# A change to a kernel

A Trainium2 kernel in raw Bass. Each change is traced through the code before it is run; then its result is given, and at the end why.

## The inputs

From the reference program:

~~~python
D_MODEL = 1024
BATCH = 1
SEQ = 512
DEPTH = 2
N_MIXERS = 2
SSM_GROUP = 16
SSM_GROUPS = D_MODEL // SSM_GROUP
SSM_STATE = 64
DT_MIN = 1e-3
DT_MAX = 1e-1
SSM_C_STD = 0.5
SB_HEADS = 16
SB_HEAD_DIM = D_MODEL // SB_HEADS
Q_BLOCK = 128
FFN_HIDDEN = -(-8 * D_MODEL // (3 * 256)) * 256
DEEPNORM_ALPHA = (2 * DEPTH) ** 0.25
DEEPNORM_BETA = (8 * DEPTH) ** -0.25
LN_EPS = 1e-5
N_SSM_LAYERS = (DEPTH + 1) // 2
N_SB_LAYERS = DEPTH // 2
A_GROUPS = 8
A_GROUP_DIM = 64
A_WIDTH = A_GROUPS * A_GROUP_DIM
A_CHUNK = 128
B_HEADS = 8
B_HEAD_DIM = 64
B_WIDTH = B_HEADS * B_HEAD_DIM
B_BRANCHES = ((128, 1), (512, 4), (2048, 16))
B_BLOCK = 128
C_HEADS = 4
C_DK = 128
C_DV = 256
C_GATE_RANK = 16
C_TAU = 16.0
C_CHUNK = 64
D_FF = 2816
CONV_W = 3
EPS = 1e-6
NEG = -1e30
N_EVEN = (DEPTH + 1) // 2
N_ODD = DEPTH // 2
EVEN_IN = 2 * A_WIDTH + 3 * B_WIDTH
ODD_IN = 2 * C_HEADS * C_DK + 2 * C_HEADS * C_DV + C_GATE_RANK
_drawn_inputs = setup_inputs
def setup_inputs(seed=0):
    out = dict(first_inputs(seed))
    for name, value in second_inputs(seed + 1).items():
        if name != "x":
            out[name + "_2"] = value
    return out
def setup_inputs(seed=0):
    import zlib
    import numpy as np
    out = dict(_drawn_inputs(seed))
    spreads = {}
    factors = {'ssm_a_re': 8.0,
     'ev_a_ln_g_2': 3.069,
     'ev_a_ln_b_2': 8.0,
     'ev_q_g_2': 8.0,
     'ev_k_g_2': 8.0,
     'ffn_conv_b_2': 6.837}
    for name, (base, spread) in spreads.items():
        noise = np.random.default_rng([zlib.crc32(name.encode()), seed]).standard_normal(out[name].shape)
        drawn = base * np.exp(spread * noise) if base else spread * noise
        out[name] = __import__('jax').numpy.asarray(drawn.astype(out[name].dtype))
    for name, factor in factors.items():
        out[name] = (out[name] * factor).astype(out[name].dtype)
    return out
~~~

## The kernel

This version passes the check below. Parts that the changes do not touch are left out, as marked.

~~~python
import math
from contextlib import ExitStack
import concourse.bass as bass
from concourse import mybir
ALU = mybir.AluOpType
ACT = mybir.ActivationFunctionType
AX = mybir.AxisListType
F32 = mybir.dt.float32
F32R = mybir.dt.float32r
I32 = mybir.dt.int32
P = 128
SEQ = 512
D = 1024
DC = D // P
TT = SEQ // P
FFN = 2816
FC = FFN // P
# ... lines 18 to 41 left out
TILE = 2048
# ... lines 43 to 70 left out
def build_blocks(nc, t, out):
    ST = plan_stages()
    run = list(ST)
    with ExitStack() as ctx:
# ... lines 75 to 92 left out
        bank = [psum[:, i, :] for i in range(8)]
# ... lines 94 to 96 left out
        wlo, _ = new("w_lo", [P, 2, TILE], F32R)
        xhi, xhi_at = new("x_hi", [P, DC, SEQ], F32R)
        xlo, _ = new("x_lo", [P, DC, SEQ], F32R)
        res, res_at = new("residual", [P, DC, SEQ])
        hhi, hid_at = new("hidden_hi", [P, FC, SEQ], F32R)
        hlo, _ = new("hidden_lo", [P, FC, SEQ], F32R)
        tmp_a, tmp_at = new("tmp_a", [P, 2, SEQ])
        tmp_b, _ = new("tmp_b", [P, 2, SEQ])
        tmp_c, _ = new("tmp_c", [P, 2, SEQ])
        sq, _ = new("squares", [P, 2, SEQ])
        ident, _ = new("ident", [P, P])
        ones_mean, _ = new("ones_mean", [P, P])
        ones, _ = new("ones", [P, P])
        eps_ln, _ = new("eps_ln", [P, 1])
        eps_rms, _ = new("eps_rms", [P, 1])
        one_col, _ = new("one_col", [P, 1])
        pool_pad, _ = new("pool_pad", [P, 1])
        marks, _ = new("marks", [P, 16])
        NROW = 12 * DC
        CROW = (TAPS + 1) * FC
        SROW = 8
        prm, _ = new("params", [P, NROW + 2 * CROW + SROW])
# ... lines 119 to 128 left out
        d_bc, _ = new("d_rows", [P, 512])
# ... lines 130 to 170 left out
        after, _ = new("mask_after", [P, P])
        up_to, _ = new("mask_up_to", [P, P])
        ident_r, _ = new("ident_rounded", [P, P], F32R)
        not_past, _ = new("not_past", [P, P], F32R)
# ... lines 175 to 200 left out
        head_mean, _ = new("head_mean", [P, P])
# ... lines 202 to 222 left out
        chunk_mask, _ = new("chunk_mask", [P, P])
# ... lines 224 to 242 left out
        x_ready, x_permuted = sem("x_ready"), sem("x_permuted")
        ln_sums, ln_xc, ln_sq, ln_sq_used, ln_n, ln_a, ln_hi = (
            sem(n) for n in "ln_sums ln_xc ln_sq ln_sq_used ln_n ln_a ln_hi".split())
# ... lines 246 to 270 left out
        def linker(eng, s):
            count = [0]
            def link(ins):
                count[0] += 1
                ins.then_inc(s, 1)
                eng.wait_ge(s, count[0])
# ... lines 277 to 317 left out
        def _(sp):
# ... lines 319 to 330 left out
            for hf in range(2):
                sp.dma_start(d_bc[hf * 64:hf * 64 + 64, :],
                             t["ssm_d"][:, hf * 512:hf * 512 + 512].to_broadcast([64, 512])).then_inc(ld_d, 16)
# ... lines 334 to 370 left out
        def _(pool):
            link = linker(pool, pool_link)
            link(nc.gpsimd.memset(ident[:, :], 0.0))
            nc.gpsimd.affine_select(out=ident[:, :], in_=ident[:, :], compare_op=ALU.not_equal, fill=1.0, base=0,
                                    pattern=[[-1, P]], channel_multiplier=1).then_inc(consts, 1)
            link(nc.gpsimd.memset(after[:, :], 1.0))
            nc.gpsimd.affine_select(out=after[:, :], in_=after[:, :], compare_op=ALU.is_gt, fill=0.0, base=0,
                                    pattern=[[1, P]], channel_multiplier=-1).then_inc(consts, 1)
            link(nc.gpsimd.memset(up_to[:, :], 1.0))
            nc.gpsimd.affine_select(out=up_to[:, :], in_=up_to[:, :], compare_op=ALU.is_ge, fill=0.0, base=0,
                                    pattern=[[-1, P]], channel_multiplier=1).then_inc(consts, 1)
            pool.wait_ge(mask_ones, 1)
            nc.gpsimd.affine_select(out=chunk_mask[:, :], in_=chunk_mask[:, :], compare_op=ALU.is_ge, fill=0.0, base=0,
                                    pattern=[[1, P]], channel_multiplier=-1).then_inc(consts, 1)
            nc.gpsimd.memset(toe[:, :, :, :, :], 0.0).then_inc(toe_zero, 1)
            pool.wait_ge(c_copied, 16)
            pool.wait_ge(lam_ready, 1)
            pool.wait_ge(tr_u, 8)
            shape = [P, 4, LAGS, GH]
            def still():
                nc.gpsimd.tensor_tensor(pool_pad[:, :], one_col[:, :], one_col[:, :], ALU.mult)
            with pool.Fori(0, PAIRS // 4) as i:
                js = bass.ds(i * 4, 4)
                l4, neg4 = ([x[:, ri, :, js].rearrange("p k j -> p j k").unsqueeze(3).to_broadcast(shape) for ri in range(2)]
                            for x in (lam, lam_neg))
                c4 = [ct[:, ri, js, :].unsqueeze(2).to_broadcast(shape) for ri in range(2)]
                wr, wi = w_re[:, js, :, :], w_im[:, js, :, :]
                nc.gpsimd.tensor_tensor(wr, c4[0], l4[0], ALU.mult).then_inc(pool_link, 1)
                nc.gpsimd.tensor_tensor(w_tmp[:, :, :, :], c4[1], neg4[1], ALU.mult).then_inc(pool_link, 1)
                nc.gpsimd.tensor_tensor(wi, c4[0], neg4[1], ALU.mult).then_inc(pool_link, 1)
                pool.wait_ge(pool_link, i * 5 + 6)
                still()
                nc.gpsimd.tensor_tensor(wr, wr, w_tmp[:, :, :, :], ALU.add).then_inc(pool_link, 1)
                pool.wait_ge(pool_link, i * 5 + 7)
                still()
                nc.gpsimd.tensor_tensor(w_tmp[:, :, :, :], c4[1], neg4[0], ALU.mult).then_inc(pool_link, 1)
                pool.wait_ge(pool_link, i * 5 + 8)
                still()
                nc.gpsimd.tensor_tensor(wi, wi, w_tmp[:, :, :, :], ALU.add).then_inc(w_ready, 1)
                pool.wait_ge(w_ready, i + 1)
            pool.wait_ge(toe_zero, 1)
            pool.wait_ge(k_copied, 4)
            for s in range(TOE_POOL, TAU):
                toeplitz_rows(pool, s, toe_last)
            pool.wait_ge(tr_x, 8)
            pool.wait_ge(tr_u, 8)
            pool.wait_ge(ld_d, 32)
            nc.gpsimd.tensor_tensor(xnat[:, :, :], xnat[:, :, :], d_bc[:, :].unsqueeze(1).to_broadcast([P, TAU, 512]),
                                    ALU.mult).then_inc(xd_ready, 1)
            sum_link = linker(pool, acc_link)
            def split_last(n):
                st = ST[norm_stage[n]]
                pool.wait_ge(whi_done, (st.it0 + st.iters) * 2 + 2)
                sum_link(nc.gpsimd.tensor_tensor(wlo[:, 1, :], wst[:, 1, :], whi[:, 1, :].bitcast(F32), ALU.subtract))
            def deviation_sums(n):
                pool.wait_ge(evac_done, chunk_done(n, 1))
                sum_link(nc.gpsimd.tensor_tensor(acc, res[:, 0, :], res[:, 1, :], ALU.add))
                pool.wait_ge(shift_done, n + 1)
                for c in range(1, DC - 1):
                    if c < 4:
                        pool.wait_ge(ln_shifted, n * DC + c + 1)
                    else:
                        pool.wait_ge(evac_done, chunk_done(n, c))
                    sum_link(nc.gpsimd.tensor_tensor(acc, res[:, 0, :] if c == 1 else acc, res[:, c, :], ALU.add))
# ... lines 435 to 440 stand in the diff
                    chunk = res[:, c, :]
                    sum_link(nc.gpsimd.tensor_tensor(acc if c == 0 else acc_sq, chunk, chunk, ALU.mult))
                    if c > 0:
                        sum_link(nc.gpsimd.tensor_tensor(acc, acc, acc_sq, ALU.add))
                split_last(n)
            deviation_sums(0)
            deviation_sums(1)
            pool.wait_ge(consts, 4)
            pool.wait_ge(x_ready, 2 * DC + 1)
            nc.gpsimd.memset(neg_ones[:, :], -1.0).then_inc(neg_ready, 1)
            nc.gpsimd.tensor_scalar(neg_up_to[:, :], up_to[:, :], -1.0, 0.0, ALU.mult, ALU.add).then_inc(neg_ready, 1)
            deviation_sums(2)
            deviation_sums(3)
            pool.wait_ge(part_done, ST["down1"].part1)
            pool.dma_start(ws_st[:, :, :], t["ev_a_ws_2"][0].rearrange("g t s -> t g s")).then_inc(ld_even, 16)
            for gi in range(2):
                pool.dma_start(mix_bias[gi * 64:gi * 64 + 64, :, :],
                               t["ev_a_bs_2"][0].rearrange("(c g) t -> g c t", g=2)[gi:gi + 1].to_broadcast([64, 4, P])).then_inc(ld_even, 16)
            for n, name in enumerate(("ev_a_ln_g_2", "ev_a_ln_b_2")):
                pool.dma_start(gv_gb[:, n, :], t[name].to_broadcast([P, 512])).then_inc(ld_even, 16)
            pool.wait_ge(x_ready, 5 * DC)
            nc.gpsimd.memset(resid4[:, :, :], 0.0).then_inc(s4_ready, 1)
            pool.wait_ge(s4_ready, 1)
            for n, m in enumerate((4, 16)):
                nc.gpsimd.affine_select(out=resid4[:, n, :].rearrange("p (a b) -> p a b", b=m),
                                        in_=resid4[:, n, :].rearrange("p (a b) -> p a b", b=m),
                                        compare_op=ALU.not_equal, fill=1.0, base=0, pattern=[[0, P // m], [-1, m]],
                                        channel_multiplier=1).then_inc(s4_ready, 1)
            pool.wait_ge(ws_copied, 2)
            for g in range(8):
                nc.gpsimd.affine_select(out=ws_t[:, g, :], in_=ws_t[:, g, :], compare_op=ALU.is_ge, fill=0.0, base=0,
                                        pattern=[[1, P]], channel_multiplier=-1).then_inc(ws_ready, 1)
            for n in range(TT):
                pool.wait_ge(gv_scaled, n + 1)
                nc.gpsimd.tensor_tensor(gv_t[:, n, :], gv_t[:, n, :], gv_gb[:, 0, :], ALU.mult).then_inc(gv_gained, 1)
                pool.wait_ge(gv_gained, n + 1)
                nc.gpsimd.tensor_tensor(gv_t[:, n, :], gv_t[:, n, :], gv_gb[:, 1, :], ALU.add).then_inc(vn_ready, 1)
            pool.wait_ge(evac_done, ST["ev_vb"].evac1)
            for p in range(4):
                if p >= 2:
                    pool.wait_ge(pv_done, 2 * p - 1)
                nc.gpsimd.tensor_copy(vb_pair[:, p % 2, :, :], vb_t[:, :, p * P:(p + 1) * P]).then_inc(vb_staged, 1)
            pool.wait_ge(gm_copied, 4)
            for c in range(4):
                nc.gpsimd.tensor_copy(xhi[:, c, :], u_f[:, c, :]).then_inc(gm_hi, 1)
                pool.wait_ge(gm_hi, c + 1)
                nc.gpsimd.tensor_tensor(xlo[:, c, :], u_f[:, c, :], xhi[:, c, :].bitcast(F32), ALU.subtract).then_inc(gm_ready, 1)
            square_sums(5)
            square_sums(6)
            pool.wait_ge(part_done, ST["cdown0"].part1)
            pool.wait_ge(x_ready, 7 * DC)
            nc.gpsimd.memset(wga[:, :, :], 0.0).then_inc(wga_zero, 1)
            pool.wait_ge(wga_zero, 1)
            pool.dma_start(wga[:, :, 0:GATE_RANK], t["od_w_in_2"][0].rearrange("(k p) n -> p k n", p=P)[:, :, 3072:3088])\
                .then_inc(ld_odd, 16)
            pool.dma_start(wa2[:, :], t["od_w_a2_2"][0]).then_inc(ld_odd, 16)
            pool.wait_ge(ld_odd, 32)
            nc.gpsimd.tensor_copy(wga_hi[:, :, :], wga[:, :, :]).then_inc(wga_hi_s, 1)
            pool.wait_ge(wga_hi_s, 1)
            nc.gpsimd.tensor_tensor(wga_lo[:, :, :], wga[:, :, :], wga_hi[:, :, :].bitcast(F32), ALU.subtract).then_inc(wga_ready, 1)
            square_sums(7)
        @block.tensor
        def _(pe):
            pe.wait_ge(consts, 1)
# ... lines 505 to 631 left out
                    nc.tensor.matmul(dst, hi, xh[:, k0 + k, :], start=(start and k == 0), stop=False)
                    nc.tensor.matmul(dst, hi, xl[:, k0 + k, :], start=False, stop=False)
                    mm = nc.tensor.matmul(dst, lo, xh[:, k0 + k, :], start=False, stop=(stop and k == kn - 1))
                return mm
            def feature_stage(name, xh, xl, ready, shift_of=None, before=None):
                st = ST[name]
                def bank_free(i, b):
                    if st.evacs == 2:
                        pe.wait_ge(evac_done, i * 2 + (st.evac0 + b % 2 - 1))
                    else:
                        pe.wait_ge(evac_done, i * 4 + (st.evac0 + b - 3))
                pe.wait_ge(evac_done, st.evac0)
                def units4(i, between=None):
                    pe.wait_ge(wlo_done, i * 2 + (st.it0 * 2 + 1))
                    wh, wl = tile_view(whi, name, 0), tile_view(wlo, name, 0)
                    for k in range(DC):
                        if between is not None:
                            between(k)
                        pe.wait_ge(*ready(k))
                        for u in range(2):
                            if k == 0:
                                bank_free(i, u)
                            hi, lo = wh[:, k, u * P:(u + 1) * P], wl[:, k, u * P:(u + 1) * P]
                            nc.tensor.matmul(bank[u], hi, xh[:, k, :], start=(k == 0), stop=False)
                            nc.tensor.matmul(bank[u], hi, xl[:, k, :], start=False, stop=False)
                            mm = nc.tensor.matmul(bank[u], lo, xh[:, k, :], start=False, stop=(k == DC - 1))
                            if k == DC - 1:
                                mm.then_inc(part_done, 1)
                    pe.wait_ge(wlo_done, i * 2 + (st.it0 * 2 + 2))
                    for u in range(2):
                        bank_free(i, 2 + u)
                        products(bank[2 + u], name, 1, u * P, DC, xh, xl, 0, True, True).then_inc(part_done, 1)
                if shift_of is None:
                    with pe.Fori(0, st.iters) as i:
                        units4(i)
                else:
                    units4(0, before)
                    shift(shift_of)
                    units4(1)
            def down_stage(name, shift_of=None):
                st = ST[name]
                pe.wait_ge(evac_done, st.evac0)
                def units2(i):
                    for u in range(2):
                        pe.wait_ge(evac_done, i * 2 + (st.evac0 + u - 1))
                        for half in range(2):
                            pe.wait_ge(hid_ready, st.pair0 - (1 - half) * DOWN_K)
                            pe.wait_ge(wlo_done, i * 4 + ((st.it0 + u) * 2 + half + 1))
                            mm = products(bank[u][:, :], name, half, 0, DOWN_K, hhi, hlo, half * DOWN_K, half == 0, half == 1)
                            mm.then_inc(part_done, 1)
                pairs = st.iters // 2
                if shift_of is None:
                    with pe.Fori(0, pairs) as i:
                        units2(i)
                else:
                    with pe.Fori(0, pairs // 2) as i:
                        units2(i)
                    shift(shift_of)
                    with pe.Fori(0, pairs // 2) as i:
                        units2(i + pairs // 2)
            def shift(n):
                pe.wait_ge(acc_link, acc_count(n - 1) + 1)
                nc.tensor.matmul(bank[4], ones[:, :], acc[:, :], start=True, stop=True).then_inc(shift_done, 1)
            def mean_square(n, c, first, last):
# ... lines 696 to 701 stand in the diff
                        mean_square(n, c, c == 0, c == DC - 1)
                    return
                pe.wait_ge(acc_link, acc_count(n - 1) + 13)
# ... lines 705 to 716 stand in the diff
                def units8(i, between):
                    for half in range(2):
                        pe.wait_ge(wlo_done, i * 2 + (st.it0 * 2 + half + 1))
                        wh, wl = tile_view(whi, name, half), tile_view(wlo, name, half)
                        for n in range(TT):
                            pe.wait_ge(evac_done, i * 8 + (st.evac0 + 4 * half + n - 7))
                            dst = bank[4 * half + n][:, 0:256]
                            for k in range(DC):
                                hi, lo = xh[:, k, n * P:(n + 1) * P], xl[:, k, n * P:(n + 1) * P]
                                nc.tensor.matmul(dst, hi, wh[:, k, :], start=(k == 0), stop=False)
                                nc.tensor.matmul(dst, hi, wl[:, k, :], start=False, stop=False)
                                mm = nc.tensor.matmul(dst, lo, wh[:, k, :], start=False, stop=(k == DC - 1))
                            mm.then_inc(part_done, 1)
                            if between is not None and half == 1 and n == 0:
                                between()
                if early is None:
                    with pe.Fori(0, st.iters) as i:
                        units8(i, None)
                else:
                    for i in range(st.iters):
                        units8(i, early if i == st.iters - 1 else None)
            def stick_scores(h):
                if h == 0:
                    pe.wait_ge(evac_done, ST["v"].evac1 - 4)
                    pe.wait_ge(mask_rounded, 1)
                elif h == 1:
                    pe.wait_ge(evac_done, ST["v"].evac1 - 1)
                else:
                    pe.wait_ge(w_done, 2 * (h - 2) + 1)
                half = slice((h % 2) * 64, (h % 2) * 64 + 64)
                flat = psum[:, 4 * (h % 2):4 * (h % 2) + 3, :].rearrange("p b n -> p (b n)")
                nc.tensor.matmul(flat[:, 0:SEQ].rearrange("p (j q) -> p j q", j=TT), ident_r[:, :],
                                 not_past[:, :].unsqueeze(1).to_broadcast([P, TT, P]), start=True, stop=False,
                                 skip_group_check=True)
                for j in range(TT):
                    own = slice(j * P, (j + 1) * P)
                    mm = nc.tensor.matmul(flat[:, own], k_f[half, h // 2, own], q_f[half, h // 2, own], start=False,
                                          stop=True, skip_group_check=True)
                mm.then_inc(z_done, 1)
                if h >= 2:
                    pe.wait_ge(w_done, 2 * (h - 2) + 2)
                for j in (0, 2, 1):
                    mm = nc.tensor.matmul(flat[:, REST[j]:REST[j] + SEQ - (j + 1) * P], k_f[half, h // 2, j * P:(j + 1) * P],
                                          q_f[half, h // 2, (j + 1) * P:SEQ], start=(j != 2), stop=True,
                                          skip_group_check=True)
                mm.then_inc(z_done, 1)
            def stick_sums(h):
                flat = psum[:, 4 * (h % 2):4 * (h % 2) + 3, :].rearrange("p b n -> p (b n)")
                sp = stick[h % 6]
                pe.wait_ge(sp_done, 2 * h + 1)
                nc.tensor.matmul(flat[:, 0:SEQ], neg_up_to[:, :], sp[:, 0:SEQ], start=False, stop=True, skip_group_check=True)
                pe.wait_ge(sp_done, 2 * h + 2)
                for j in range(TT - 1):
                    mm = nc.tensor.matmul(flat[:, REST[j]:REST[j] + P], neg_ones[:, :], sp[:, (j + 1) * P:(j + 2) * P],
                                          start=False, stop=True, skip_group_check=True)
                mm.then_inc(cs_done, 1)
                for c0, c1 in ((512, 1024), (1024, STICK)):
                    nc.tensor.matmul(flat[:, c0:c1], neg_up_to[:, :], sp[:, c0:c1], start=False, stop=True,
                                     skip_group_check=True)
                pe.wait_ge(sums_done, 3 * h + 3)
                for to, c0, c1 in ((REST[1] + P, 2 * P, 3 * P), (REST[0] + P, 0, 2 * P)):
                    mm = nc.tensor.matmul(flat[:, to:to + c1 - c0], neg_ones[:, :], drop_sum[:, h % 2, c0:c1], start=False,
                                          stop=True, skip_group_check=True)
# ... lines 780 to 888 left out
            def gate_low():
                pe.wait_ge(wga_ready, 1)
                for k in range(DC):
                    nc.tensor.matmul(bank[4], wga_hi[:, k, :], xhi[:, k, :], start=(k == 0), stop=False)
                    nc.tensor.matmul(bank[4], wga_hi[:, k, :], xlo[:, k, :], start=False, stop=False)
                    mm = nc.tensor.matmul(bank[4], wga_lo[:, k, :], xhi[:, k, :], start=False, stop=(k == DC - 1))
# ... lines 895 to 958 left out
            for name in run:
                if name == "glu":
                    feature_stage(name, hhi, hlo, lambda k: (hid_ready, (k % 4) * 2 + k // 4 + 1))
                elif name == "ssm_out":
                    feature_stage(name, hhi[:, DC:2 * DC, :], hlo[:, DC:2 * DC, :], lambda k: (hid_ready, DC + k + 1), 0)
                    norm(0)
                elif name == "gu0":
                    feature_stage(name, xhi, xlo, lambda k: (x_ready, 1 * DC + k + 1))
# ... lines 967 to 969 left out
                elif name == "q":
                    feature_stage(name, xhi, xlo, lambda k: (x_ready, 2 * DC + k + 1))
                elif name == "k":
                    feature_stage(name, xhi, xlo, lambda k: (x_ready, 2 * DC + k + 1))
                elif name == "v":
                    token_stage(name, xhi, xlo, lambda: stick_scores(0))
                    stick_attention()
                elif name == "w_o":
                    feature_stage(name, hhi, hlo, lambda k: (o_ready, k + 2), 2, last_mix)
                    norm(2)
                elif name == "gu1":
                    feature_stage(name, xhi, xlo, lambda k: (x_ready, 3 * DC + k + 1))
# ... lines 982 to 985 left out
                elif name == "ev_u":
                    feature_stage(name, xhi, xlo, lambda k: (x_ready, 4 * DC + k + 1))
                elif name == "ev_v":
                    token_stage(name, xhi, xlo)
                    even_tables()
                elif name == "ev_qk":
                    feature_stage(name, xhi, xlo, lambda k: (x_ready, 4 * DC + k + 1))
                    gated_mlp()
                elif name == "ev_vb":
                    pe.wait_ge(qk_ln, 8)
                    pe.wait_ge(gm_copied, 4)
                    token_stage(name, xhi, xlo)
                    dilated_attention()
                elif name == "ev_out":
                    feature_stage(name, xhi, xlo, lambda k: (gm_ready, k + 1) if k < 4 else (b_ready, k - 4 + 2))
                    norm(5)
                elif name in ("conv0", "conv1"):
                    chunks0 = (5 if name == "conv0" else 7) * DC
                    feature_stage(name, xhi, xlo, lambda k: (x_ready, chunks0 + k + 1))
                elif name in ("cdown0", "cdown1"):
# ... lines 1006 to 1008 left out
                    else:
                        pe.wait_ge(evac_done, ST[name].evac1)
                        for n in range(TT):
                            for c in range(DC):
                                mm = nc.tensor.transpose(bank[2 * n + c // 4][:, (c % 4) * P:(c % 4 + 1) * P],
                                                         res[:, c, n * P:(n + 1) * P], ident[:, :])
                                if c % 4 == 3:
                                    mm.then_inc(tr_out, 1)
                elif name == "od_q":
                    feature_stage(name, xhi, xlo, lambda k: (x_ready, 6 * DC + k + 1))
                    gate_low()
                elif name == "od_k":
                    feature_stage(name, xhi, xlo, lambda k: (x_ready, 6 * DC + k + 1))
                    gate_up()
                elif name == "od_v":
                    pe.wait_ge(la_lin, GLA_HEADS)
                    token_stage(name, xhi, xlo)
                elif name == "od_r":
                    feature_stage(name, xhi, xlo, lambda k: (x_ready, 6 * DC + k + 1))
                    linear_attention()
                elif name == "od_out":
                    feature_stage(name, xhi, xlo, lambda k: (go_ready, k + 1))
                    norm(7)
        @block.scalar
        def _(act):
# ... lines 1034 to 1125 left out
            def layer_norm(n, affine):
# ... lines 1127 to 1132 left out
                for c in range(DC + 1):
                    if c < DC:
                        act.wait_ge(ln_n, n * DC + c + 1)
                        g, b = (prm[:, col + c:col + c + 1] for col in affine)
                        if n < 3:
                            nc.scalar.activation(xhi[:, c, :], res[:, c, :], ACT.Identity, bias=b, scale=g).then_inc(ln_hi, 1)
                        nc.scalar.activation(res[:, c, :], res[:, c, :], ACT.Identity, bias=b, scale=g).then_inc(ln_a, 1)
                    if n == 3 and c > 0:
                        act.wait_ge(ln_a, n * DC + c)
                        if c > 2:
                            act.wait_ge(ln_sq_used, c - 2)
                        nc.scalar.activation(sq[:, (c - 1) % 2, :], res[:, c - 1, :], ACT.Square).then_inc(ln_sq, 1)
            def rms_norm(n):
                if n > 4:
# ... lines 1147 to 1149 left out
                    nc.scalar.activation(sq[:, 0, :], res[:, DC - 1, :], ACT.Square).then_inc(ln_sq, 1)
# ... lines 1151 to 1154 left out
                for c in range(DC):
                    act.wait_ge(rms_t, (n - 4) * DC + c + 1)
                    nc.scalar.copy(xhi[:, c, :], tmp_c[:, c % 2, :]).then_inc(ln_hi, 1)
# ... lines 1158 to 1195 left out
            def feature_stage(name, func, dst):
                st = ST[name]
                def body(i, split_next):
                    for half in range(2):
                        for u in range(2):
                            n = 2 * half + u
                            act.wait_ge(part_done, i * 4 + (st.part0 + n + 1))
                            nc.scalar.activation(dst[:, bass.ds(i * 4 + n, 1), :], bank[n].unsqueeze(1), func).then_inc(evac_done, 1)
# ... lines 1204 to 1414 left out
        def _(dve):
# ... lines 1416 to 1432 left out
            V.tensor_copy(ident_r[:, :], ident[:, :])
            V.tensor_scalar(not_past[:, :], after[:, :], -1.0, 2.0 ** 100, ALU.add, ALU.mult).then_inc(mask_rounded, 1)
            dve.wait_ge(ld_a, 48)
            V.tensor_copy(a_st[:, 2, :].rearrange("j (g p) -> j g p", g=2),
                          dt_st[:, :].unsqueeze(2).to_broadcast([PAIRS, 2, GP])).then_inc(a_rows, 1)
# ... lines 1438 to 1481 left out
            def cmul(o, a, b, tmp):
# ... lines 1483 to 1486 left out
                tt(o[0], o[0], tmp[0], ALU.subtract)
# ... lines 1488 to 1490 left out
            def power(k, n):
                return [lam[:, ri, k:k + 1, :].to_broadcast([P, n, PAIRS]) for ri in range(2)]
# ... lines 1493 to 1496 left out
            V.tensor_copy(ll[:, 0, :, :], lam[:, 0, TAU:TAU + 1, :].to_broadcast([P, 2, PAIRS]))
# ... lines 1498 to 1511 left out
            tt(s(14), s(14), s(15), ALU.subtract)
            tt(s(17), s(14), s(12), ALU.mult)
            cmul([bb[:, ri, 0:GH, :] for ri in range(2)], [bt[:, ri, :, :] for ri in range(2)],
                 [s(16 + ri).unsqueeze(1).to_broadcast([P, GH, PAIRS]) for ri in range(2)],
                 [l_tmp[:, ri, :, :] for ri in range(2)])
            link(V.tensor_copy(bb[:, :, GH:2 * GH, :], bb[:, :, 0:GH, :]))
            V.memset(marks[:, 11:12], 0.0).then_inc(x_ready, DC)
            shape = [P, 4, TAU, GH]
            with dve.Fori(0, 4) as i:
                for buf in range(2):
                    n = i * 2 + buf
                    js = bass.ds(i * 8 + buf * 4, 4)
                    lv = [lam_rev[:, ri, :, js].rearrange("p k j -> p j k").unsqueeze(3).to_broadcast(shape)
                          for ri in range(2)]
                    bv = [bb[:, ri, 0:GH, js].rearrange("p h j -> p j h").unsqueeze(2).to_broadcast(shape) for ri in range(2)]
# ... lines 1527 to 1533 left out
                    V.tensor_tensor(o[0], o[0], v_tmp[:, 0], ALU.subtract)
# ... lines 1535 to 1540 left out
            for n in (1, 2, 4):
                cmul(decay_power(n, n), decay_power(0, n), [x.to_broadcast([P, n, PAIRS]) for x in decay_power(n - 1, 1)],
# ... lines 1543 to 1548 left out
            def advance(to, of, power, n, m):
                flat = [P, n, m, 2 * PAIRS]
                prod = s_tmp[:, 0:n * m * 2 * PAIRS].rearrange("p (g t x) -> p g t x", g=n, t=m)
                for k in range(2):
                    scan(V.tensor_tensor(prod, power[k].to_broadcast(flat), of.to_broadcast(flat), ALU.mult))
# ... lines 1554 to 1559 left out
            def power(t0, n):
                return [seg_pow[:, k, t0:t0 + n, :, :].rearrange("p t r j -> p t (r j)").unsqueeze(1) for k in range(2)]
# ... lines 1562 to 1571 left out
            def put_gelu(n):
                f = (n % 2) * 4 + n // 2
                dve.wait_ge(gelu_done, n + 1)
                V.tensor_copy(hhi[:, f, :], y_gelu[:, n % 4, :]).then_inc(zhi_done, 1)
                dve.wait_ge(zhi_done, n + 1)
                V.tensor_tensor(hlo[:, f, :], y_gelu[:, n % 4, :], hhi[:, f, :].bitcast(F32), ALU.subtract).then_inc(hid_ready, 1)
# ... lines 1578 to 1581 left out
            def split(it, half):
                dve.wait_ge(whi_done, it * 2 + half + 1)
                V.tensor_tensor(wlo[:, half, :], wst[:, half, :], whi[:, half, :].bitcast(F32),
                                ALU.subtract).then_inc(wlo_done, 1)
# ... lines 1586 to 1600 left out
            def put_hidden(src, m, count):
                V.tensor_copy(hhi[:, bass.ds(m, 1), :], src).then_inc(zhi_done, 1)
                dve.wait_ge(zhi_done, count)
                V.tensor_tensor(hlo[:, bass.ds(m, 1), :], src, hhi[:, bass.ds(m, 1), :].bitcast(F32),
                                ALU.subtract).then_inc(hid_ready, 1)
# ... lines 1606 to 1617 left out
            def residual(bank_, m, n):
                here = res[:, bass.ds(m, 1), :]
                if n == 0 and m < 4:
                    V.scalar_tensor_tensor(here, x_f[:, m:m + 1, :], ALPHA, bank_.unsqueeze(1), ALU.mult, ALU.add).then_inc(evac_done, 1)
                elif n is None or n > 4:
                    V.tensor_tensor(here, here, bank_.unsqueeze(1), ALU.add).then_inc(evac_done, 1)
                else:
                    V.scalar_tensor_tensor(here, here, ALPHA, bank_.unsqueeze(1), ALU.mult, ALU.add).then_inc(evac_done, 1)
            def square(n, c):
                if c < 4:
                    dve.wait_ge(ln_shifted, n * DC + c + 1)
                else:
                    dve.wait_ge(evac_done, chunk_done(n, c))
                if c == DC - 1:
                    dve.wait_ge(acc_link, acc_count(n - 1) + 3)
                V.tensor_tensor(dev_slot[c], res[:, c, :], res[:, c, :], ALU.mult).then_inc(dev_sq, 1)
            def shift(n):
                dve.wait_ge(shift_done, n + 1)
                dve.wait_ge(evac_done, chunk_done(n, 3))
                for c in range(DC):
                    before = x_f[:, c, :] if n == 0 and c >= 4 else res[:, c, :]
                    V.scalar_tensor_tensor(res[:, c, :], bank[4], -1.0 / (2 * P * (1.0 if c < 4 else ALPHA)), before,
                                           ALU.mult, ALU.add).then_inc(ln_shifted, 1)
                    if 1 <= c <= 4:
                        square(n, c - 1)
            def out_stage(name, n):
                st = ST[name]
                if 0 < n < 4:
                    for c in range(DC):
                        link(V.tensor_tensor(res[:, c, :], xhi[:, c, :].bitcast(F32), xlo[:, c, :].bitcast(F32), ALU.add))
                for c in range(DC):
                    dve.wait_ge(part_done, st.part0 + c + 1)
                    if n < 4 and c >= 4:
                        dve.wait_ge(ln_shifted, n * DC + c + 1)
                    residual(bank[c % 4], c, n)
                    if n < 4 and c >= 4:
                        square(n, c)
                    if n < 4 and c == 3:
                        shift(n)
                    if c % 2 == 1 and c < DC - 1:
                        split(st.it0 + 1 + c // 4, c % 4 // 2)
            def down_stage(name, n=None):
                st = ST[name]
                def unit(i, u, ahead, late=False):
                    split(i + (st.it0 + u + 1), 0)
                    dve.wait_ge(part_done, i * 2 + (st.part0 + 2 * u + 2))
                    if late:
                        dve.wait_ge(ln_shifted, n * DC + i + u + 1)
                    residual(bank[u], i + u, n)
                    if late:
                        square(n, i + u)
                    if ahead:
                        split(i + (st.it0 + u + 1), 1)
                looped = st.iters // 2 if n is not None and n < 4 else st.iters - 2
                with dve.Fori(0, looped // 2) as i:
                    for u in range(2):
                        unit(i * 2, u, True)
                if n is not None and n < 4:
                    shift(n)
                    for c in range(looped, DC):
                        unit(c - c % 2, c % 2, c < DC - 1, True)
                elif n is not None:
                    for u in range(2):
                        unit(looped, u, u == 0)
                else:
                    unit(looped, 0, True)
                    dve.wait_ge(part_done, st.part1)
                    residual(bank[1], DC - 1, n)
            def pass_split(n):
                dve.wait_ge(acc_link, acc_count(n))
                V.memset(marks[:, 15:16], 0.0).then_inc(wlo_done, 1)
            def norm(n):
                dve.wait_ge(ln_m2, n + 1)
                dve.wait_ge(ln_sums, 2 * n + 2)
# ... lines 1692 to 1713 stand in the diff
                    for half in range(2):
                        for u in range(2):
                            n = 2 * half + u
                            dve.wait_ge(part_done, i * 4 + (st.part0 + n + 1))
                            V.tensor_scalar(dst[:, bass.ds(i * 4 + n, 1), :], bank[n].unsqueeze(1), scale, 0.0,
                                            ALU.mult, ALU.add).then_inc(evac_done, 1)
                        split_next(half)
                stage_loop(name, body)
            def token_stage(name, dst, hold=False):
                st = ST[name]
                def body(i, split_next):
                    for half in range(2):
                        for n in range(TT):
                            dve.wait_ge(part_done, i * 8 + (st.part0 + 4 * half + n + 1))
                            V.tensor_copy(dst[:, n, bass.ds(i * 512 + half * 256, 256)],
                                          bank[4 * half + n][:, 0:256]).then_inc(evac_done, 1)
                        if not (hold and half):
                            split_next(half)
                stage_loop(name, body)
            def stick_abs(h):
                z = psum[:, 4 * (h % 2):4 * (h % 2) + 3, :].rearrange("p b n -> p (b n)")
                for part in range(2):
                    dve.wait_ge(z_done, 2 * h + part + 1)
                    V.tensor_scalar(stick[h % 6][:, STICK_PARTS[part]].bitcast(I32), z[:, STICK_PARTS[part]].bitcast(I32), SIGN, None,
                                    ALU.bitwise_or).then_inc(abs_done, 1)
            def stick_soft(h):
                z = psum[:, 4 * (h % 2):4 * (h % 2) + 3, :].rearrange("p b n -> p (b n)")
                sp = stick[h % 6]
                for part in range(2):
                    dve.wait_ge(ln_part, 2 * h + part + 1)
                    V.scalar_tensor_tensor(sp[:, STICK_PARTS[part]], z[:, STICK_PARTS[part]], 0.0, sp[:, STICK_PARTS[part]],
                                           ALU.max, ALU.add).then_inc(sp_done, 1)
                dve.wait_ge(sp_done, 2 * h + 2)
                if h >= 2:
                    dve.wait_ge(cs_done, 2 * (h - 2) + 2)
                total = drop_sum[:, h % 2, :]
                V.tensor_tensor(total[:, 2 * P:3 * P], sp[:, REST[2]:REST[2] + P], sp[:, 3 * P:4 * P], ALU.add).then_inc(sums_done, 1)
                V.tensor_tensor(total[:, 0:P], sp[:, REST[1]:REST[1] + P], sp[:, 2 * P:3 * P], ALU.add).then_inc(sums_done, 1)
                dve.wait_ge(sums_done, 3 * h + 1)
                V.tensor_tensor(total[:, P:2 * P], sp[:, REST[1] + P:REST[1] + 2 * P], total[:, 2 * P:3 * P],
                                ALU.add).then_inc(sums_done, 1)
            def put_pair(p):
                dve.wait_ge(o_done, p + 1)
                V.tensor_copy(hhi[:, p, :], bank[7]).then_inc(o_hi, 1)
                dve.wait_ge(o_hi, p + 1)
                V.tensor_tensor(hlo[:, p, :], bank[7], hhi[:, p, :].bitcast(F32), ALU.subtract).then_inc(o_ready, 1)
            def v_stage():
                st = ST["v"]
                for i in range(st.iters):
                    for half in range(2):
                        last = i == st.iters - 1 and half == 1
                        for n in range(TT):
                            dve.wait_ge(part_done, i * 8 + (st.part0 + 4 * half + n + 1))
                            V.tensor_copy(v_t[:, n, i * 512 + half * 256:i * 512 + half * 256 + 256],
                                          bank[4 * half + n][:, 0:256]).then_inc(evac_done, 1)
                            if last and n == 0:
                                stick_abs(0)
                            if last and n == 1:
                                stick_soft(0)
                        if not last:
                            split(i + st.it0 + 1, half)
            def stick_attention():
                for h in range(HEADS):
                    if h >= 4 and h % 2 == 0:
# ... lines 1778 to 1785 left out
            def rms(n, gcol):
                dve.wait_ge(act_link, 2 * n + 2)
                first = (n - 4) * DC
                for c in range(DC + 1):
                    if 2 <= c < DC:
                        dve.wait_ge(x_ready, n * DC + c - 1)
                    if c < DC:
                        V.scalar_tensor_tensor(tmp_c[:, c % 2, :], res[:, c, :], prm[:, gcol + c:gcol + c + 1], rstd_all,
# ... lines 1794 to 1796 left out
                    if c >= 1:
                        m = c - 1
                        dve.wait_ge(ln_hi, 3 * DC + first + m + 1)
                        V.tensor_tensor(xlo[:, m, :], tmp_c[:, m % 2, :], xhi[:, m, :].bitcast(F32), ALU.subtract).then_inc(x_ready, 1)
# ... lines 1801 to 1826 left out
            def put_x(src, m, hi_sem, ready, count):
                V.tensor_copy(xhi[:, bass.ds(m, 1), :], src).then_inc(hi_sem, 1)
                dve.wait_ge(hi_sem, count)
                V.tensor_tensor(xlo[:, bass.ds(m, 1), :], src, xhi[:, bass.ds(m, 1), :].bitcast(F32),
                                ALU.subtract).then_inc(ready, 1)
            link = linker(dve, ev_link)
            def gate_norm():
# ... lines 1834 to 1839 left out
                for n in range(TT):
                    V.tensor_scalar(gv_t[:, n, :], gv_t[:, n, :], gv_mv[:, n, 0:1], gv_rs[:, n:n + 1],
                                    ALU.subtract, ALU.mult).then_inc(gv_scaled, 1)
            def gated_mlp():
# ... lines 1844 to 1848 left out
                for c in range(4):
                    dve.wait_ge(gm_done, c + 1)
                    V.tensor_tensor(mixed[:, c % 2, :].rearrange("p (n t) -> p n t", n=TT),
                                    gm_bank[c].rearrange("p (n t) -> p n t", n=TT),
                                    mix_bias[:, c, :].unsqueeze(1).to_broadcast([P, TT, P]), ALU.add).then_inc(step_link, 1)
# ... lines 1854 to 1867 left out
            def dilated_attention(values):
# ... lines 1869 to 1881 left out
                def put_pair(p):
                    dve.wait_ge(pv_done, p * 2 + 3)
                    put_x(bank[7].unsqueeze(1), p + 4, b_hi, b_ready, p + 1)
# ... lines 1885 to 1912 left out
            def cumulate():
# ... lines 1914 to 1918 left out
                V.scalar_tensor_tensor(la[:, :, :].rearrange(flat), la[:, :, :].rearrange(flat), 0.0, ge[:, :, :].rearrange(flat),
                                       ALU.min, ALU.subtract).then_inc(st_link, 1)
# ... lines 1921 to 1925 left out
                V.tensor_tensor(gks[:, :, :].rearrange("p h (n s) -> p (h n) s", s=GLA_CHUNK),
                                c4[:, :, GLA_CHUNK - 1:GLA_CHUNK].to_broadcast([P, GLA_HEADS * GLA_CHUNKS, GLA_CHUNK]), c4,
                                ALU.subtract).then_inc(last_done, 1)
# ... lines 1929 to 1936 left out
            def linear_attention():
                for h in range(GLA_HEADS):
                    dve.wait_ge(at_done, h + 1)
                    V.tensor_tensor(attn_t[:, h, :, :], bank[4 + h].rearrange("p (n s) -> p n s", n=TT),
                                    chunk_mask[:, :].unsqueeze(1).to_broadcast([P, TT, P]), ALU.mult).then_inc(at_ready, 1)
# ... lines 1942 to 2059 left out
~~~

## The check

Each version is built for the chip and then run in the instruction-level simulator with its race detector on. The run must end, and the outputs must be finite and agree with the reference within bounds. A version can fail by a data race, a semaphore race, a deadlock, NaN or inf, wrong values, a read of memory that it has not written, or a refusal by the build. The simulator fills memory that was never written with NaN and refuses most reads of bytes that still belong to an earlier tile.

## Change 1, to the kernel above

~~~diff
--- before.py
+++ after.py
@@ -435,6 +435,11 @@
                     pool.wait_ge(dev_sq, n * DC + c + 1)
                     sum_link(nc.gpsimd.tensor_tensor(acc_sq, acc_sq, dev_slot[c], ALU.add))
                 split_last(n)
+                if n < 3:
+                    for c in range(DC):
+                        pool.wait_ge(ln_a, n * DC + c + 1)
+                        nc.gpsimd.tensor_tensor(xlo[:, c, :], res[:, c, :], xhi[:, c, :].bitcast(F32),
+                                                ALU.subtract).then_inc(x_ready, 1)
             def square_sums(n):
                 for c in range(DC - 1):
                     pool.wait_ge(evac_done, chunk_done(n, c))
@@ -696,6 +701,9 @@
                 pe.wait_ge(ln_sq, sq_count(n) + c + 1)
                 nc.tensor.matmul(bank[7 if n == 4 else 5], ones_mean[:, :], sq[:, c % 2, :], start=first,
                                  stop=last).then_inc(ln_sq_used, 1)
+            def keep_running(count):
+                for _ in range(count):
+                    nc.tensor.matmul(bank[7], ident_r[:, :], hhi[:, 0, :], start=True, stop=True)
             def norm(n):
                 if n == 4:
                     for c in range(DC):
@@ -705,12 +713,14 @@
                 nc.tensor.matmul(bank[5], ones_mean[:, :], acc[:, :], start=True, stop=False)
                 if n > 4:
                     mean_square(n, 0, False, True)
+                    keep_running(13)
                     return
                 pe.wait_ge(evac_done, chunk_done(n, DC - 1))
                 nc.tensor.matmul(bank[5], ones_mean[:, :], res[:, DC - 1, :], start=False, stop=True).then_inc(ln_sums, 1)
                 nc.tensor.matmul(bank[6], ones_mean[:, :], acc_sq[:, :], start=True, stop=False)
                 pe.wait_ge(dev_sq, (n + 1) * DC)
                 nc.tensor.matmul(bank[6], ones_mean[:, :], dev_slot[DC - 1], start=False, stop=True).then_inc(ln_sums, 1)
+                keep_running(19)
             def token_stage(name, xh, xl, early=None):
                 st = ST[name]
                 pe.wait_ge(evac_done, st.evac0)
@@ -1692,22 +1702,15 @@
                 V.tensor_tensor(variance, bank[6], mean_sq, ALU.subtract).then_inc(ln_var, 1)
                 def centre(c):
                     V.tensor_tensor(res[:, c, :], res[:, c, :], mean, ALU.subtract).then_inc(ln_xc, 1)
-                def low(m):
-                    dve.wait_ge(ln_a, n * DC + m + 1)
-                    V.tensor_tensor(xlo[:, m, :], res[:, m, :], xhi[:, m, :].bitcast(F32), ALU.subtract).then_inc(x_ready, 1)
                 centre(0)
                 centre(1)
                 dve.wait_ge(act_link, 2 * n + 2)
                 for c in range(DC):
                     dve.wait_ge(ln_xc, n * DC + c + 1)
                     V.tensor_tensor(res[:, c, :], res[:, c, :], rstd_all, ALU.mult).then_inc(ln_n, 1)
-                    if n < 3 and c > 0:
-                        low(c - 1)
                     if c + 2 < DC:
                         centre(c + 2)
                 pass_split(n)
-                if n < 3:
-                    low(DC - 1)
             def copy_stage(name, dst, scale):
                 st = ST[name]
                 def body(i, split_next):
~~~

### Trace

1. Hunks in order.
- Pool `deviation_sums`: for n<3, after `split_last(n)`, eight ops read `res` and `xhi`, write `xlo`, wait on `ln_a` and increment `x_ready`.
- PE: a new `keep_running(count)` multiplies `ident_r` by `hhi[:, 0, :]` into `bank[7]`, with no semaphore.
- PE `norm`: 13 such matmuls for n>4, 19 for n<4, none for n=4.
- DVE `norm`: `low` and its three uses are removed, with the wait on `ln_a` and the `x_ready` increments.

2. Count of `x_ready`. `V.memset(marks[:, 11:12], 0.0).then_inc(x_ready, DC)` gives 8. Pool then gives 9..16 for n=0, 17..24 for n=1 and 25..32 for n=2. `gu0` waits for DC+k+1 = 9..16, `q` for 2*DC+k+1 = 17..24 and `gu1` for 25..32. `rms(4)` goes on from 32: `ev_u` waits for 33 first. No value is missing or doubled.

3. Can two engines' increments of `x_ready` mix? The DVE memset comes long before DVE's own `ln_n` of norm 0, which ACT waits for before the `ln_a` that Pool waits for. At the other end, DVE's norm 4 follows `gu1` and `down1`, and PE enters `gu1`'s last products only after `x_ready` 32. `part_done` carries that to DVE. The two groups of increments are separated at both ends, so no wait can be met by the wrong engine.

4. First trip on Pool, n=0, c=0: `pool.wait_ge(ln_a, 1)`. ACT does `activation(xhi[:, c, :]...)` and then `activation(res[:, c, :]...)` with `ln_a`. The second activation is behind the first on a queue that the PSUM page of the Trainium skill calls strict FIFO for ScalarE, so `ln_a` follows the `xhi` write as well as the `res` write. A middle trip, n=1 c=4, waits for 13; the last, n=2 c=7, waits for 24. ACT's counts are n*8+c+1, the same. Norm 3 also increments `ln_a`, but only beyond 24.

5. Is the Pool op legal and its value right? All operands are SBUF; `xlo` is F32R and `xhi` is read with `bitcast(F32)`. That is the same form as Pool's `wlo[:, 1, :]` op in `split_last` and as the removed DVE op. The formula is unchanged, res − xhi, on the affine result.

6. Same-engine hazard on Pool: the GPSIMD page warns that consecutive Pool instructions do not order different cores. The eight subtractions write distinct chunks and read only what ACT wrote; the next Pool op, `deviation_sums(n+1)`, reads `res` after `evac_done`. Each core keeps to its own partitions here. Nothing depends across cores.

7. Write after read on `xlo`. Earlier PE readers of `xlo` finished before `ln_sums`, since PE matmuls complete in order, and DVE waits `ln_sums` 2n+2 before `ln_n`. The DVE reader `xhi + xlo` in `out_stage` (n=2) precedes DVE's own `ln_n`. Both are carried by `ln_a` to Pool.

8. Who overwrites `res` while Pool still reads it? The next DVE writes of `res`, in `down0`, `w_o` or `down1`, need `part_done` of stages whose matmuls wait for all eight `x_ready` values of that norm. In `units4` the increment is only at k=7, after `pe.wait_ge(*ready(k))`. That also restores for DVE the view of `ln_a` which the removed `low` gave.

9. Deadlock question: `low` now stands behind `split_last(n)`, which waits `whi_done` for the next stage's second half. Formerly `low(DC - 1)` already stood behind `pass_split(n)`, which waits `acc_count(n)`, including that split. Now chunks 0..6 are delayed too. Could `whi_done` need those? PE signals nothing between k=0 and k=7, so no consumer makes progress from a partial set that could feed ACT. `pass_split` waits only for `acc_link`, which the new ops do not increment. No cycle appears in the printed lines.

10. Pool's own later waits: `pool.wait_ge(x_ready, 2 * DC + 1)` comes after `deviation_sums(1)`, whose increments reach 24 on completion. It passes.

11. `keep_running` shapes: `ident_r` [128,128] F32R, `hhi[:, 0, :]` [128,512] F32R, output 512 fp32, one bank. `ident_r` is written by DVE before `mask_rounded`; PE reaches norm 0 after `hid_ready` increments that DVE makes much later, so the write is covered. `hhi[:, 0, :]` has been written under its name by `put_gelu` (n=0 gives f=0) before norm 0.

12. Is `bank[7]` free of readers? `norm(2)`: `put_pair` reads `bank[7]`, and `w_o` waits `o_ready` up to 9. `norm(5)`: the dilated `put_pair` reads it, and `ev_out` waits `b_ready` up to 5. `norm(7)`: DVE reads `bank[4 + h]`, and `od_out` waits `go_ready` up to 8, whose producers are left out. `norm(3)` is followed by `norm(4)`, which writes bank 7 on the same queue with a fresh start, and its reader waits for those matmuls. `norm(0)`, `norm(1)` and `norm(6)` come after stages using no bank beyond 0 to 4. The statistics of these norms are in 5 and 6, untouched.

13. Who overwrites `hhi[:, 0, :]` while it is read? Stage evacuations into hidden need `part_done` of later matmuls, and matmuls complete in order, so those are closed. Open candidates do not wait for PE again, among them Pool's DMAs into `ws_st`, `mix_bias` and `gv_gb` after `part_done` of `down1`, the `neg_ones` memset after `x_ready` 17, and the `wga` memset after `x_ready` 56. If any of these shares the first 2 KiB of `hidden_hi`, it races with `keep_running`. Their addresses are in left-out lines. The stick attention writes `hhi[:, p, :]` while its own tables live, which speaks against `neg_ones` there; for the others nothing printed decides.

14. Weighing: the moved subtraction is ordered on all sides, counts agree, and no wait is stranded. The riskiest new access is the `hhi[:, 0, :]` read at the end of norms 3 and 6; printed evacuations are closed by `part_done`, while aliased loads are unresolved. The forecast is a pass, with a data race over the hidden buffer as the main alternative.

Verdict before the run: it passes the check (chance of passing: 60 in 100).

### Result

The version read memory that it had not written, or went out of bounds.

~~~text
RuntimeError: Attempt to read data for sbuf tensor hidden_hi_55 (id: 13) accessed memory that's potentially conflicting with
  - u_feat_121 (line 81, 
~~~

## Trying a fix

The message says that a read of `hidden_hi` meets bytes conflicting with `u_feat`, then is cut after "line 81,", so it names no reading instruction. The change's new read of `hidden_hi` is `hhi[:, 0, :]` in `keep_running`. `norm(0)` to `norm(3)` follow stages that fill `hidden_hi` by name, and `norm(4)` makes no such call. `norm(5)` follows `ev_u` and `gated_mlp`; `u_f`, likely `u_feat`, was filled there and lies over chunk 0, while `ev_out` reads `xhi` and nothing restores `hhi`. `norm(7)` likely meets the same with the odd layer's tiles. The operand must hold defined data at every norm. `xhi` would race, because the norm rewrites it after `ln_sums` or the like. `not_past` is a written F32R constant, already multiplied by `ident_r` in `stick_scores`, and serves all calls.

~~~diff
--- before.py
+++ after.py
@@ -704,5 +704,6 @@
             def keep_running(count):
                 for _ in range(count):
-                    nc.tensor.matmul(bank[7], ident_r[:, :], hhi[:, 0, :], start=True, stop=True)
+                    nc.tensor.matmul(bank[7].rearrange("p (j q) -> p j q", j=TT), ident_r[:, :],
+                                     not_past[:, :].unsqueeze(1).to_broadcast([P, TT, P]), start=True, stop=True)
             def norm(n):
                 if n == 4:
~~~

The added matmuls no longer touch `hidden_hi`, so neither `u_feat` nor later tiles over it can conflict. The operand form, 4 times 128 columns into one 512-column bank, is that of `stick_scores`, and the products stay finite at 2**100. DVE writes `not_past` before the `hid_ready` increments that PE awaits. No count changes. The remaining risks are a tile placed over `not_past` or `ident_rounded` in left-out lines, and an unseen user of `bank[7]` at `norm(7)`. Chance of passing: 84 in 100.

The patched version passed the check.

The run confirms that the patched version passes the check, and it was not run on a chip. Dropping the `hhi` operand cures the fault; all seven calls, the 13 and 19 matmuls and the moved subtraction stay, and no order is added. That `u_f` is `u_feat` and lies over chunk 0, and the trouble at `norm(7)`, were guesses at left-out lines. The cut message does not show which of the seven calls was refused, so the call at `norm(5)` is an inference too. "because the norm rewrites it" is false for `norm(3)`: `layer_norm` writes `xhi` only `if n < 3`.

## Why change 1 failed

The rule comes from the stated check: most reads under one name of bytes that still belong to another tensor are refused, this matmul's among them, even where the result is thrown away.

Before the change the printed PE reads of `hhi` stood in stages that first wait for writes made under that name: `hid_ready` for `glu`, `ssm_out` and `down_stage`, and `o_ready` for `w_o`. `keep_running` had no such wait and followed whichever stage came last.

On a chip the old operand would only put meaningless values into `bank[7]`. Nothing printed reads them, and by the PSUM page a later matmul with `first_mm` overwrites. So only the checker objects (not run on a chip).

The trace in hindsight. Step 11 stopped too early. It closed with the true sentence "`hhi[:, 0, :]` has been written under its name by `put_gelu` (n=0 gives f=0) before norm 0", which covers one call out of seven. The call for n=5 was never asked who last wrote those bytes. The printed branches of the `for name in run` loop stand in the order `ev_u`, `ev_v`, `ev_qk`, `ev_vb`, `ev_out`, then `norm(5)`, with no printed write of `hhi` for them: the dilated `put_pair` uses `put_x`, which writes `xhi` and `xlo`. And `new("hidden_hi", ...)` hands out `hid_at`, a hint that other tensors are placed there.

Step 13 came near: it asked whether aliases share the first 2 KiB, but only as a later writer racing with the read, and only for Pool's loads and memsets. It did not ask whether an earlier alias still owned the bytes. Step 14 then kept that risk at norms 3 and 6, away from the likely place. The possible race it named is absent from the patched version, since that version no longer reads `hhi` there.

The moved subtraction of steps 2 to 10 stands in the patched version. Two smaller slips did not bear on the result: step 1 counts three uses of `low`, where the diff removes its definition and two calls, and step 6 names `deviation_sums(n+1)` as Pool's next op, which after n=1 is the `neg_ones` memset.

To carry over. When an added instruction reads a buffer whose address other tensors may reuse, ask at every point where it is issued which name last wrote those bytes, even if the result is thrown away.
